# A change to a kernel

A Trainium2 kernel in raw Bass. Each change is traced through the code before it is run; then its result is given, and at the end why.

## The inputs

From the reference program:

~~~python
D_MODEL = 1024
BATCH = 1
SEQ = 256
DEPTH = 2
DEC_BATCH = 8
DEC_SEQ = 4
PAST_LEN = 256
PAGE_SIZE = 128
N_A_LAYERS = DEPTH // 2
N_B_LAYERS = DEPTH - N_A_LAYERS
GDN_DK = 128
GDN_DV = 128
GDN_HEADS = D_MODEL // GDN_DK
GDN_QK = GDN_HEADS * GDN_DK
GDN_VW = GDN_HEADS * GDN_DV
GDN_CONV_CH = 2 * GDN_QK + GDN_VW
GDN_IN = GDN_CONV_CH + GDN_VW + 2 * GDN_HEADS
CONV_W = 4
GDN_CHUNK = 64
DIFF_HEADS = 8
DIFF_DH = D_MODEL // (2 * DIFF_HEADS)
ROPE_THETA = 10000.0
Q_BLOCK = 128
N_GROUPS = 4
EXP_PER_GROUP = 8
N_EXPERTS = N_GROUPS * EXP_PER_GROUP
D_FF_EXPERT = 512
TOP_K = 2
MOE_BLOCK = 128
EPS = 1e-6
kernel_name = 'yoco_gdn_diffattn_hmoe_step'
F32 = jnp.float32
~~~

The reference program's inputs, by name, type and shape:

~~~text
x_prompt: float32 [1, 256, 1024]
x_sample: float32 [8, 4, 1024]
state_delta: float32 [1, 8, 8, 128, 128]
state_conv: float32 [1, 8, 3, 3072]
cache_k: float32 [20, 128, 8, 128]
cache_v: float32 [20, 128, 8, 128]
page_table: int32 [8, 2]
norm_a: float32 [1, 1024]
w_in_a: float32 [1, 1024, 4112]
conv_w_a: float32 [1, 4, 3072]
a_log: float32 [1, 8]
dt_bias: float32 [1, 8]
onorm_a: float32 [1, 128]
w_out_a: float32 [1, 1024, 1024]
kv_norm: float32 [1024]
w_kv: float32 [1024, 2048]
norm_b: float32 [1, 1024]
w_q_b: float32 [1, 1024, 1024]
lam_b: float32 [1, 4, 64]
subln_b: float32 [1, 128]
w_out_b: float32 [1, 1024, 1024]
norm_m: float32 [2, 1024]
w_rg: float32 [2, 1024, 4]
b_rg: float32 [2, 4]
w_re: float32 [2, 1024, 32]
b_re: float32 [2, 32]
w_gate_e: float32 [2, 32, 1024, 512]
w_up_e: float32 [2, 32, 1024, 512]
w_down_e: float32 [2, 32, 512, 1024]
final_norm: float32 [1024]
~~~

## The kernel

This version passes the check below. Parts that the changes do not touch are left out, as marked.

~~~python
import math
from contextlib import ExitStack
import numpy as np
import concourse.bass as bass
from concourse import mybir
F32 = mybir.dt.float32
U32 = mybir.dt.uint32
I32 = mybir.dt.int32
ACT = mybir.ActivationFunctionType
ALU = mybir.AluOpType
AX = mybir.AxisListType
D_MODEL = 1024
# ... lines 13 to 24 left out
DH = 64
N_GROUPS = 4
EXP_PER_GROUP = 8
N_EXPERTS = 32
D_FF_EXPERT = 512
TOP_K = 2
# ... lines 31 to 33 left out
T_ALL = SEQ + T_DEC
TILE_ROWS = [128, 128, T_DEC]
TOK_TILES = len(TILE_ROWS)
KT = D_MODEL // 128
FT = D_FF_EXPERT // 128
SLOTS = 64
MAIN_GROUPS = N_EXPERTS // 2
OVER_LEVELS = -(-T_ALL // SLOTS) - 1
OVER_GROUPS = -(-((TOP_K * T_ALL) // SLOTS - 1) // 2)
FAR = 1e30
NOWHERE = 1024.0
SLOT_COUNT = 10
SLOT_COLS = KT * D_FF_EXPERT
SBUF_START = 16512
def shape_constants():
# ... lines 49 to 55 left out
    c["lanes"] = np.tile(p, (128, 1))
# ... lines 57 to 96 left out
def gdn_phase(nc, m):
    ctx, sems = ExitStack(), []
    with ctx:
        def sb(name, shape, dt=F32):
            return ctx.enter_context(nc.sbuf_tensor(f"gdn_{name}", shape, dt))
# ... lines 102 to 104 left out
        NT, rows, H = TOK_TILES, TILE_ROWS, HEADS
        at = [slice(128 * t, 128 * t + rows[t]) for t in range(NT)]
        resid, ident, ones = m["resid"], m["ident"], m["ones"]
# ... lines 108 to 147 left out
        ss = sb("ss", [128, NT])
# ... lines 149 to 345 left out
        def _(pool):
            P = nc.gpsimd
# ... lines 348 to 381 left out
        def _(act):
# ... lines 383 to 408 left out
            def silu_z(p):
                z = ozT[:, 2 * p:2 * p + 2, :]
                act.wait_ge(s["z_kept"], 2 * p + 2)
                A.activation(z, z, ACT.Silu).then_inc(s["zs_made"], 1)
            def silu_qkv(p, a):
# ... lines 414 to 416 left out
                A.activation(qkv[:, a, :, 0:SEQ], acc[:, a, :, 0:SEQ], ACT.Silu).then_inc(s["silued"], 1)
                A.activation(qkv[:, a, :, SEQ:].rearrange("p s (b c) -> p s b c", c=DEC_SEQ),
                             acc[:, a, :, DEC0:].rearrange("p s (b c) -> p s b c", c=DEC_STRIDE)[:, :, :, 0:DEC_SEQ], ACT.Silu).then_inc(s["silued"], 1)
# ... lines 420 to 424 left out
            def head_logs(p):
                for a in range(2):
# ... lines 427 to 429 left out
                    A.activation(osum[:, a, :], YB[a][:, 0:T_ALL], ACT.Ln, scale=1.0 / DK, bias=small[:, 0:1]).then_inc(s["olog"], 1)
            def roots(p):
                act.wait_ge(s["logs2"], 4 * p + 4)
                for a in range(2):
                    A.activation(rn[:, a], rn[:, a], ACT.Exp, scale=-0.5).then_inc(s["roots2"], 1)
            def head_roots(p):
                act.wait_ge(s["olog"], 2 * p + 2)
                A.activation(osum[:], osum[:], ACT.Exp, scale=-0.5).then_inc(s["oroot"], 1)
            def decays(p):
# ... lines 439 to 442 left out
                for a in range(2):
                    if a == 0:
                        act.wait_ge(s["rows_in"], 32 * p + 32)
# ... lines 446 to 448 left out
            def turned(p):
                for a in range(2):
# ... lines 451 to 454 left out
                    for t in range(2):
                        kt, vt = YB[a][:, 256 * t:256 * t + 128], YB[a][:, 256 * t + 128:256 * t + 256]
                        A.activation(vb[:, a, t, :], vt, ACT.Copy, scale=beta[:, t, h:h + 1]).then_inc(s["kv_kept"], 1)
                        A.activation(kg[:, a, t, :], kt, ACT.Copy, scale=beG[:, t, h:h + 1]).then_inc(s["kv_kept"], 1)
                        A.activation(kd[:, a, t, :], kt, ACT.Copy, scale=eL[:, t, h:h + 1]).then_inc(s["kv_kept"], 1)
                act.wait_ge(s["kv_T"], 3 * p + 3)
                for a in range(2):
                    h = 2 * p + a
                    kt, vt = CB[0][0:T_DEC, 256 * a:256 * a + 128], CB[0][0:T_DEC, 256 * a + 128:256 * a + 256]
                    for dst, src, by in ((vb, vt, beta), (kg, kt, beG), (kd, kt, eL)):
                        A.activation(dst[0:T_DEC, a, 2, :], src, ACT.Copy, scale=by[0:T_DEC, 2, h:h + 1]).then_inc(s["kv_kept"], 1)
# ... lines 466 to 546 left out
        def _(dve):
            V = nc.vector
            n_links = [0]
            def link(ins):
                n_links[0] += 1
                ins.then_inc(s["v"], 1)
                dve.wait_ge(s["v"], n_links[0])
            V.memset(idle, 0.0).then_inc(s["idle_set"], 1)
            link(V.memset(small[:], EPS))
            V.memset(ss[:], 1.0).then_inc(s["squares"], 1)
# ... lines 557 to 561 left out
            for t in range(NT):
                for j in range(2):
                    dve.wait_ge(s["xT_made"], 2 * t + (j + 1 if t < 2 else 2))
                    bank, w = (PB, NB, YB)[t], rows[t]
                    V.tensor_tensor(xT[:, 4 * j:4 * j + 4, at[t]], bank[j][:, 0:4 * w].rearrange("p (k r) -> p k r", k=4),
                                    gain[:, 4 * j:4 * j + 4].unsqueeze(2).broadcast_to([128, 4, w]), ALU.mult).then_inc(s["xT_kept"], 1)
            dve.wait_ge(s["roots"], 1)
            link(V.reciprocal(ss[:, :], ss[:, :]))
            for t in range(NT):
                r = rows[t]
                V.tensor_scalar(rdiag[0:r, at[t]], ident[0:r, 0:r], ss[0:r, t:t + 1], None, ALU.mult).then_inc(s["diag_made"], 1)
            dve.wait_ge(s["rstd_made"], 1)
            dve.wait_ge(s["xT_kept"], 6)
# ... lines 575 to 617 left out
            def conv(p, i):
# ... lines 619 to 621 left out
                if p:
                    dve.wait_ge(s["silued"], 4 * (p - 1) + 2 * a + 2)
# ... lines 624 to 630 left out
            def squares(p, a):
                dve.wait_ge(s["silued"], 4 * p + 2 * a + 2)
                V.tensor_tensor(qk2[:, a], qkv[:, a, 0:2, :], qkv[:, a, 0:2, :], ALU.mult).then_inc(s["squares2"], 1)
            def normed(p):
# ... lines 635 to 637 left out
                dve.wait_ge(s["rows_in"], 32 * p + 32)
# ... lines 639 to 642 left out
            def decays(p):
                dve.wait_ge(s["rows_in"], 32 * p + 32)
# ... lines 645 to 819 left out
        def _(pe):
# ... lines 821 to 827 left out
            for t in range(NT):
# ... lines 829 to 832 left out
                for k in range(KT):
                    last = T.transpose(bank[k // 4][:, r * (k % 4):r * (k % 4) + r], xv[:, k, :], ident[0:r, 0:r])
                    if k % 4 == 3:
                        last.then_inc(s["xT_made"], 1)
# ... lines 837 to 843 left out
            def project(p, i, lo=0, hi=KT):
                a, j = UNITS[i]
                if p == 0 and i == 0:
                    pe.wait_ge(s["xT_kept"], 5 if lo == 0 else 6)
# ... lines 848 to 1139 left out
def attn_phase(nc, m):
    ctx, sems = ExitStack(), []
    with ctx:
        def sb(name, shape, dt=F32):
            return ctx.enter_context(nc.sbuf_tensor(f"at_{name}", shape, dt))
# ... lines 1145 to 1147 left out
        NT, rows, H = TOK_TILES, TILE_ROWS, HEADS
        at = [slice(128 * t, 128 * t + rows[t]) for t in range(NT)]
        resid, ident, ones = m["resid"], m["ident"], m["ones"]
        ss = sb("ss", [128, NT])
        rstd = sb("rstd", [128, NT])
# ... lines 1153 to 1162 left out
        Pu = sb("P", [128, 2, SCORES * 2])
# ... lines 1164 to 1166 left out
        P = sb("sP", [128, T_ALL])
# ... lines 1168 to 1203 left out
        def _(sp):
            m["attn_weights"](sp, (4, 5), slot_in)
            def keys(pair, b):
                for i in range(N_PAGES):
                    page = sp.value_load(pages[0:1, 4 * pair + 2 * b + i:4 * pair + 2 * b + i + 1], min_val=0, max_val=N_PHYS - 1)
                    sp.dma_start(Kc[:, b, i, :], caches[0][:, bass.ds(page, 1), :].rearrange("s o n -> s (o n)")).then_inc((s["K0_in"], s["K1_in"])[b], 16)
            def values(pair):
                for b in range(2):
                    for i in range(N_PAGES):
                        page = sp.value_load(pages[0:1, 4 * pair + 2 * b + i:4 * pair + 2 * b + i + 1], min_val=0, max_val=N_PHYS - 1)
                        sp.dma_start(Vc[:, b, i, :], caches[1][:, bass.ds(page, 1), :].rearrange("s o n -> s (o n)")).then_inc(s["V_in"], 16)
# ... lines 1215 to 1256 left out
        def _(act):
            A = nc.scalar
            act.wait_ge(s["squares"], 1)
            for t in range(NT):
                r = rows[t]
                A.activation(sq[0:r, :], resid[0:r, t, :], ACT.Square, accum_out=ss[0:r, t:t + 1]).then_inc(s["squares"], 1)
                act.wait_ge(s["squares"], t + 2)
            A.activation(rstd[:, :], ss[:, :], ACT.Sqrt, scale=1.0 / D_MODEL, bias=m["eps"][:, 0:1]).then_inc(s["roots"], 1)
# ... lines 1265 to 1267 left out
            act.wait_ge(s["inverse"], 1)
            def v_kept(half, t, made):
                act.wait_ge(s["kv_made"], made)
                src = vbanks[t] if t < 2 else few
                A.activation(v_t[0:rows[t], t, 512 * half:512 * half + 512], src[0:rows[t], :], ACT.Copy, scale=rstd[0:rows[t], t:t + 1]).then_inc(s["kv_kept"], 1)
# ... lines 1273 to 1287 left out
            def sample_exp(pair):
                act.wait_ge(s["S_kept"], pair + 1)
                A.activation(P[:, :], P[:, :], ACT.Exp, bias=mx[:, 1:2], scale=DH ** -0.5, accum_out=sm[:, 0:1]).then_inc(s["S_exp"], 1)
# ... lines 1291 to 1294 left out
            def head_exp(i, u):
                act.wait_ge(s["sc_kept"], 2 * i + u + 1)
                for t in range(2):
                    for c in range(2):
                        lo = SCORES * c + 128 * t
                        n = 128 * (t + 1)
                        A.activation(Pu[:, u, lo:lo + n], Pu[:, u, lo:lo + n], ACT.Exp, bias=mxu[:, u, 2 * t + c:2 * t + c + 1],
                                     scale=DH ** -0.5, accum_out=smu[:, u, 2 * t + c:2 * t + c + 1]).then_inc(s["sc_exp"], 1)
# ... lines 1303 to 1305 left out
            def head_out(i, u):
# ... lines 1307 to 1310 left out
                for t in range(2):
                    A.activation(o_junk[:, t, :], V_bank[:, 256 * u + 128 * t:256 * u + 128 * t + 128], ACT.Square, accum_out=o_ss[:, t, h:h + 1]).then_inc(s["on_sq"], 1)
# ... lines 1313 to 1319 left out
            for i in range(STEPS):
# ... lines 1321 to 1335 left out
                else:
                    act.wait_ge(s["od_sum"], 1)
                    A.activation(rot[:, 0:256], S_bank[:, 0:256], ACT.Ln, scale=1.0 / DK, bias=m["eps"][:, 0:1]).then_inc(s["od_log"], 1)
                    act.wait_ge(s["od_log"], 1)
                    A.activation(rot[:, 0:256], rot[:, 0:256], ACT.Exp, scale=-0.5).then_inc(s["od_root"], 1)
# ... lines 1341 to 1343 left out
            A.activation(o_ss[:, :, :], o_ss[:, :, :], ACT.Ln, scale=1.0 / DK, bias=m["eps"][:, 0:1]).then_inc(s["on_log"], 1)
            act.wait_ge(s["on_log"], 1)
            A.activation(o_ss[:, :, :], o_ss[:, :, :], ACT.Exp, scale=-0.5).then_inc(s["on_root"], 1)
            for t in range(2):
                for j in range(2):
                    act.wait_ge(s["onT_made"], 2 * t + j + 1)
                    A.activation(oT[:, 4 * j:4 * j + 4, at[t]], B[2 * t + j][:, :].rearrange("p (h r) -> p h r", h=4), ACT.Copy, scale=subln[:, 0:1]).then_inc(s["onT_kept"], 1)
        @block.vector
        def _(dve):
            V = nc.vector
            st = {"n": 0}
            def link(ins):
                st["n"] += 1
                ins.then_inc(s["v"], 1)
                dve.wait_ge(s["v"], st["n"])
            V.memset(ss[:], 1.0).then_inc(s["squares"], 1)
            dve.wait_ge(m["attn_in"], 16 * 5)
            for x in range(2):
                for t in range(NT):
                    for j in range(2 if t < 2 else 1):
                        dve.wait_ge(s["xT_made"], 2 * t + j + 1)
                        w = 4 if t < 2 else KT
                        V.tensor_tensor(XK[:, x, 4 * j:4 * j + w, at[t]], B[2 * t + j][:, 0:w * rows[t]].rearrange("p (k r) -> p k r", k=w),
                                        gains[:, x, 4 * j:4 * j + w].unsqueeze(2).broadcast_to([128, w, rows[t]]), ALU.mult).then_inc(s["xT_kept"], 1)
# ... lines 1368 to 1371 left out
            dve.wait_ge(s["roots"], 1)
            V.reciprocal(rstd[:, :], rstd[:, :]).then_inc(s["inverse"], 1)
            dve.wait_ge(s["inverse"], 1)
            for a, b in ((cosr, m["cos"]), (sinr, m["sin"])):
                V.tensor_tensor(a[:], b, rstd[:, :].unsqueeze(2).broadcast_to([128, NT, DH // 2]), ALU.mult).then_inc(s["turns_made"], 1)
# ... lines 1377 to 1435 left out
            def sample_weights(pair):
# ... lines 1437 to 1439 left out
                V.tensor_scalar(P[:, :], P[:, :], sm[:, 1:2], None, ALU.mult).then_inc(s["a_made"], 1)
# ... lines 1441 to 1511 left out
            for g in range(4):
                V.tensor_tensor(resid[0:T_DEC, 2, 256 * g:256 * g + 256], resid[0:T_DEC, 2, 256 * g:256 * g + 256], B[4][32 * g:32 * g + 32, 0:256], ALU.add).then_inc(s["out_kept"], 1)
            for t in range(2):
                for j in range(2):
                    dve.wait_ge(s["out_made"], 2 * t + j + 2)
                    V.tensor_tensor(resid[:, t, 512 * j:512 * j + 512], resid[:, t, 512 * j:512 * j + 512], out_banks[2 * t + j][:, :], ALU.add).then_inc(s["out_kept"], 1)
            dve.wait_ge(s["out_kept"], 8)
        @block.tensor
        def _(pe):
            T = nc.tensor
            for t in range(NT):
                xv = resid[0:rows[t], t, :].rearrange("p (c k) -> p k c", k=KT)
                for k in range(KT):
                    bank, col = (B[2 * t + k // 4], 128 * (k % 4)) if t < 2 else (B[4], T_DEC * k)
                    last = T.transpose(bank[:, col:col + rows[t]], xv[:, k, :], ident[0:rows[t], 0:rows[t]])
                    if k % 4 == 3 and t < 2 or k == KT - 1:
                        last.then_inc(s["xT_made"], 1)
            def project(half, j):
                pe.wait_ge(slot_in[3 * half + j], 16)
                for t in range(2):
                    if half:
                        pe.wait_ge((s["rotated"], s["kv_kept"], s["q_rotated"])[j], t + 1)
                    elif j < 2:
                        pe.wait_ge(s["xT_kept"], ((2, 4), (5, 10))[j][t])
# ... lines 1536 to 1590 left out
            def sample_turned(pair):
# ... lines 1592 to 1594 left out
                T.matmul(S_bank[0:T_DEC, 416:480], P[:, 256:T_ALL], m["halves"][:, :], start=True, stop=True).then_inc(s["aT_made"], 1)
# ... lines 1596 to 1711 left out
def moe_phase(nc, m, layer):
    ctx, sems = ExitStack(), []
    with ctx:
        def sb(name, shape, dt=F32):
            return ctx.enter_context(nc.sbuf_tensor(f"moe{layer}_{name}", shape, dt))
        def pb(name, shape, dt=F32):
            return ctx.enter_context(nc.psum_tensor(f"moe{layer}_{name}", shape, dt))
        def sem(name):
            sems.append(nc.alloc_semaphore(f"moe{layer}_{name}"))
            return sems[-1]
        NT, rows = TOK_TILES, TILE_ROWS
        at = [slice(128 * t, 128 * t + rows[t]) for t in range(NT)]
# ... lines 1724 to 1731 stand in the diff
        logits = sb("logits", [128, NT, N_GROUPS + N_EXPERTS])
        gmax = sb("gmax", [128, NT])
        gexp = sb("gexp", [128, NT, N_GROUPS])
        gsum = sb("gsum", [128, NT])
        gpick = sb("gpick", [128, NT, N_GROUPS])
        gbest = sb("gbest", [128, NT])
        masked = sb("masked", [128, NT, N_EXPERTS])
        etmp = sb("etmp", [128, NT, N_EXPERTS])
        ebest = sb("ebest", [128, NT])
        top = sb("top", [128, TOP_K, NT])
        oneh = sb("oneh", [128, TOP_K, NT, N_EXPERTS])
        both = sb("both", [128, NT, N_EXPERTS])
        ktmp = sb("ktmp", [128, TOP_K, NT, N_EXPERTS])
# ... lines 1745 to 1755 left out
        pos0 = sb("pos0", [128, NT, 2])
# ... lines 1757 to 1764 left out
        oge = sb("oge", [128, TOP_K, NT, OVER_GROUPS + 1])
        olow = sb("olow", [128, TOP_K, NT])
        colhot_o = sb("colhot_o", [128, TOP_K, NT, OVER_GROUPS])
        entry_o = sb("entry_o", [128, TOP_K, NT, 2, OVER_GROUPS])
        gcol_o = sb("gcol_o", [128, TOP_K, NT, OVER_GROUPS])
        table_o = sb("table_o", [128, 2, OVER_GROUPS], U32)
        ovalf = sb("ovalf", [1, 2 * OVER_GROUPS + 2])
        ngf = sb("ngf", [1, 4])
        steer = sb("steer", [1, 2 * OVER_GROUPS + 2], I32)
        rows_in = sb("rows_in", [128, 1], U32)
        y_sb = sb("y_sb", [128, D_MODEL])
# ... lines 1776 to 1787 stand in the diff
        ps_x = pb("ps_x", [128, 2, 4, 128])
        ps_gate = pb("ps_gate", [128, D_FF_EXPERT])
        ps_up = pb("ps_up", [128, D_FF_EXPERT])
        ps_hid = pb("ps_hid", [128, FT, 128])
        ps_y = pb("ps_y", [128, 2, 512])
        ps_tab = pb("ps_tab", [128, 512])
        ps_xT = [ps_x, ps_y[:].rearrange("p a (k r) -> p a k r", k=4), ps_gate[:, 0:KT * T_DEC].rearrange("p (a k r) -> p a k r", a=2, k=4)]
        WIDE = 80
        ps_log = ps_hid[:, 0:NT, 0:N_GROUPS + N_EXPERTS]
        ps_rank = ps_up[:, 0:NT * N_EXPERTS].rearrange("p (a e) -> p a e", a=NT)
        ps_count = ps_tab[:, 64:64 + N_EXPERTS]
        ps_over = ps_tab[:, 128:128 + 2 * OVER_GROUPS]
        flat_hid = ps_hid[:].rearrange("p k r -> p (k r)")
        flat_x = [ps_x[:, n].rearrange("p k r -> p (k r)") for n in range(2)]
        ps_sum = [flat_x[0], flat_x[1], ps_tab, flat_hid, ps_up]
        ps_sum_last = [flat_x[1], ps_tab, ps_gate, flat_hid, flat_x[0], ps_up]
# ... lines 1804 to 1810 stand in the diff
        def strided(x):
# ... lines 1812 to 1818 stand in the diff
        slot_in, slot_in_b = m["slot_in"][layer], m["slot_in_b"][layer]
        half_used = [s["gate_half"], s["up_half"], s["y_half"]]
        HALF = SLOT_COLS // 2
        xn_dram = m["xn_dram"]
        W = m["expert_views"][layer]
        LAST = MAIN_GROUPS - 1
        WHOLE = (12, 72)
        def fill_b(p):
            return 16 * len([q for q in range(p % SLOT_COUNT, p + 1, SLOT_COUNT) if not WHOLE[0] <= q < WHOLE[1]])
        def fill(p):
            return 16 * (p // SLOT_COUNT + 1)
# ... lines 1830 to 1845 stand in the diff
                ahead = 0 if turns is None else turns * 5
                for half, done, landed in ((0, half_used[n], slot_in), (1, used[n], slot_in_b)):
                    sp.wait_ge(done, ahead + before + 1)
                    for e in range(2):
                        slot = (p + e) % SLOT_COUNT
                        expert = slice(2 * g + e, 2 * g + e + 1) if turns is None else bass.ds(turns * 10 + (2 * g + e), 1)
                        sp.dma_start(slots[:, slot:slot + 1, HALF * half:HALF * half + HALF], W[i // 2][:, expert, HALF * half:HALF * half + HALF]).then_inc(landed[slot], 16)
            def load_whole(p, turns):
                g, i = divmod(p, 6)
                before, n = divmod(p - SLOT_COUNT, 6)[0], ((p - SLOT_COUNT) % 6) // 2
                sp.wait_ge(used[n], turns * 5 + (before + 1))
                for e in range(2):
                    slot = (p + e) % SLOT_COUNT
                    sp.dma_start(slots[:, slot:slot + 1, :], W[i // 2][:, bass.ds(turns * 10 + (2 * g + e), 1), :]).then_inc(slot_in[slot], 16)
# ... lines 1860 to 1865 left out
            for h in range(2):
                for e in range(2):
                    slot = (94 + e) % SLOT_COUNT
                    if h == 0:
                        sp.wait_ge(used[(94 + e - SLOT_COUNT) % 6 // 2], (94 + e - SLOT_COUNT) // 6 + 1)
# ... lines 1871 to 1879 left out
            with sp.If(extra > 0):
# ... lines 1881 to 1884 left out
                with sp.Fori(0, extra) as o:
                    for i in range(6):
                        expert = sp.value_load(steer[0:1, bass.ds(o * 2 + (1 + i % 2), 1)], min_val=0, max_val=N_EXPERTS - 1)
                        sp.wait_ge(used[i // 2], o + MAIN_GROUPS)
                        for half, landed in ((0, slot_in), (1, slot_in_b)):
                            sp.dma_start(slots[:, i:i + 1, HALF * half:HALF * half + HALF], W[i // 2][:, bass.ds(expert, 1), HALF * half:HALF * half + HALF]).then_inc(landed[i], 16)
                sp.wait_ge(s["over_done"], 1)
                if layer == 0:
                    m["attn_weights"](sp, range(4), [s["reloaded"]] * 4)
                    sp.wait_ge(s["reloaded"], 64)
        @block.gpsimd
        def _(pool):
            P = nc.gpsimd
# ... lines 1898 to 1921 stand in the diff
            pool.wait_ge(s["over_ready"], 1)
            extra = pool.value_load(steer[0:1, 0:1], min_val=0, max_val=OVER_GROUPS)
            with pool.If(extra > 0):
                pool.wait_ge(s["over_ready"], 1)
                with pool.Fori(0, extra) as o:
                    gather(o + MAIN_GROUPS, table_o[:, 0, bass.ds(o, 1)])
        @block.scalar
        def _(act):
            A = nc.scalar
# ... lines 1931 to 1943 stand in the diff
            A.activation(ratio[:], ratio[:], ACT.Exp).then_inc(s["texped"], 1)
            def first_rows_kept():
                act.wait_ge(s["gx_T"], 1)
                for k in range(4, KT):
                    last = A.activation(xgT[:, k, :], ps_x[:, 1, k - 4, :], ACT.Copy, scale=norm_T[:, k:k + 1])
                last.then_inc(s["gx1_kept"], 1)
            def rows_scaled(g):
                for n in range(2):
                    act.wait_ge(*((s["gx_half"], g), (s["gx_T"], g + 1))[n])
                    for k in range(4 * n, 4 * n + 4):
                        last = A.activation(xgT[:, k, :], xgT[:, k, :], ACT.Copy, scale=norm_T[:, k:k + 1])
# ... lines 1955 to 1961 stand in the diff
            def kept(g):
                act.wait_ge(s["y_made"], g + 1)
                A.copy(y_sb[:, 512:1024], ps_y[:, 1]).then_inc(s["y1_kept"], 1)
            first_rows_kept()
            silu(0)
# ... lines 1967 to 1986 left out
        def _(dve):
            V = nc.vector
            n = [0]
            def link(ins):
                n[0] += 1
                ins.then_inc(s["v"], 1)
                dve.wait_ge(s["v"], n[0])
            V.memset(ss[:], 1.0).then_inc(s["ss_cleared"], 1)
            link(V.memset(logits[:], 0.0))
            for t in range(NT):
# ... lines 1997 to 2003 stand in the diff
            dve.wait_ge(m["router_in"][layer], 16 * 5)
            dve.wait_ge(s["logits_made"], NT)
            for t in range(NT):
                r = rows[t]
                V.scalar_tensor_tensor(logits[0:r, t, :], ps_log[0:r, t, :], rstd[0:r, t:t + 1], b_router[0:r, :], ALU.mult, ALU.add).then_inc(s["logits_kept"], 1)
            dve.wait_ge(s["logits_kept"], NT)
# ... lines 2010 to 2022 left out
            for k in range(TOP_K):
# ... lines 2024 to 2027 left out
                link(V.tensor_tensor(oneh[:, k], etmp[:], bc(ebest[:], N_EXPERTS), ALU.is_equal))
                if k == 0:
                    link(V.scalar_tensor_tensor(masked[:], oneh[:, k], -3.0 * FAR, masked[:], ALU.mult, ALU.add))
            V.tensor_tensor(both[:], oneh[:, 0], oneh[:, 1], ALU.add).then_inc(s["hots"], 1)
            V.tensor_tensor(gexp[:], lg, bc(gmax[:], N_GROUPS), ALU.subtract).then_inc(s["gdiff"], 1)
            V.tensor_tensor(ratio[:], top[:, 1, :], top[:, 0, :], ALU.subtract).then_inc(s["tdiff"], 1)
            link(V.tensor_reduce(colhot[:], oneh[:].rearrange("p k a (g e) -> p (k a) g e", e=2), AX.X, ALU.add))
            for k in range(TOP_K):
                for j in range(2):
                    V.tensor_tensor(entry[:, k, :, j, :], colhot[:, k], bc(m["token_no"][:, k, j, :], MAIN_GROUPS), ALU.mult)
            dve.wait_ge(s["ranked"], 1)
# ... lines 2039 to 2045 stand in the diff
            link(V.tensor_tensor(ktmp[:], oneh[:], lane[:].unsqueeze(1).broadcast_to([128, TOP_K, NT, N_EXPERTS]), ALU.mult))
            link(V.tensor_reduce(lpos[:], ktmp[:], AX.X, ALU.add))
            for k in range(TOP_K):
                for t in range(NT):
                    last = V.tensor_scalar(place[:, k, t, :], m["lanes"][:, :], lpos[:, k, t:t + 1], None, ALU.is_equal)
                last.then_inc(s["placed"], 1)
            V.tensor_copy(rank[:], ps_rank)
            dve.wait_ge(s["gexped"], 1)
            dve.wait_ge(s["texped"], 1)
# ... lines 2055 to 2086 left out
                        V.tensor_scalar(place_o[:, k, t, :], m["lanes"][:, :], olow[:, k, t:t + 1], None, ALU.is_equal)
# ... lines 2088 to 2099 left out
            def first_rows_kept():
                dve.wait_ge(s["first_T"], 1)
                V.tensor_tensor(xgT[:, 0:4, :], ps_x[:, 0], norm_T[:, 0:4].unsqueeze(2).broadcast_to([128, 4, 128]), ALU.mult).then_inc(s["gx0_kept"], 1)
# ... lines 2103 to 2107 left out
            def rows_turned(g):
                dve.wait_ge(s["gathered"], g * 16)
                blocks_turned(xgT, xgv, slice(0, 4)).then_inc(s["gx_half"], 1)
                blocks_turned(xgT, xgv, slice(4, KT)).then_inc(s["gx_T"], 1)
            def hid_turned(g):
                dve.wait_ge(s["hidden"], g + 1)
                blocks_turned(hidT, hidv, slice(0, FT)).then_inc(s["hid_kept"], 1)
# ... lines 2115 to 2121 stand in the diff
            def selection(g, first, where, weights):
                if not first:
                    dve.wait_ge(s["sel_T"], g)
                V.tensor_copy(gcur[:], weights).then_inc(s["gcur_made"], 1)
                dve.wait_ge(s["gcur_made"], g + 1)
                for k in range(TOP_K):
                    for t in range(NT):
                        last = V.tensor_scalar(place[:, k, t, :], m["lanes"][:, :], where[:, k, t:t + 1], gcur[:, k, t:t + 1], ALU.is_equal, ALU.mult)
# ... lines 2130 to 2132 left out
            def kept(g, made):
                dve.wait_ge(made, g + 1)
                V.tensor_copy(y_sb[:, 0:512], ps_y[:, 0]).then_inc(s["y0_kept"], 1)
# ... lines 2136 to 2171 left out
            V.tensor_copy(y_sb[:, 0:512], ps_y[:, 0]).then_inc(s["y0_kept"], 1)
# ... lines 2173 to 2184 left out
            with dve.If(extra > 0):
# ... lines 2186 to 2195 left out
                dve.sem_inc(s["over_done"], 1)
        @block.tensor
        def _(pe):
            T = nc.tensor
            def transposes(t):
                xv = resid[0:rows[t], t, :].rearrange("p (c k) -> p k c", k=KT)
                for k in range(KT):
                    last = T.transpose(ps_xT[t][:, k // 4, k % 4, 0:rows[t]], xv[:, k, :], ident[0:rows[t], 0:rows[t]])
                    if k % 4 == 3:
                        last.then_inc(s["xT_made"], 1)
            def router(t):
                pe.wait_ge(s["xT_kept"], 2 * t + 2)
                if t == 0:
                    pe.wait_ge(s["folded"], 1)
                for k in range(KT):
                    last = T.matmul(ps_hid[0:rows[t], t, 0:WIDE], xrT[:, k, at[t]], m["router_flat"][:, 36 * k:36 * k + WIDE], start=(k == 0), stop=(k == KT - 1))
                last.then_inc(s["logits_made"], 1)
# ... lines 2213 to 2219 left out
            pe.wait_ge(s["xT_kept"], 2 * NT)
            keep_busy(26)
            pe.wait_ge(s["hots"], 1)
# ... lines 2223 to 2225 left out
            T.matmul(ps_rank[:, 2, :], ones[:, :], both[:, 1, :], start=False, stop=True).then_inc(s["ranked"], 1)
# ... lines 2227 to 2245 left out
            def first_hid_T():
                pe.wait_ge(s["hidden"], 1)
# ... lines 2248 to 2285 left out
            def gate_up(g, slot, filled):
                pe.wait_ge(s["silued"], g)
                stage(g, 0, ps_gate, slot, filled)
                pe.wait_ge(s["hidden"], g)
                if not (isinstance(g, int) and g == 1):
                    pe.wait_ge(s["summed"], g * 8 - 8)
                sel_T(g - 1, flat_hid)
                stage(g, 1, ps_up, slot, filled)
                outputs_kept(g - 1)
                for i in range(4):
                    combine(g - 1, i, ps_sum)
                pe.wait_ge(s["hidden"], g + 1)
                combine(g - 1, 4, ps_sum)
# ... lines 2299 to 2310 stand in the diff
            pe.wait_ge(s["placed"], TOP_K)
            for t in range(NT):
                for k in range(TOP_K):
                    last = T.matmul(ps_tab[:, 0:2 * MAIN_GROUPS], place[0:rows[t], k, t, :], entry[0:rows[t], k, t].rearrange("p a c -> p (a c)"),
                                    start=(k == 0 and t == 0), stop=(k == TOP_K - 1 and t == NT - 1))
            last.then_inc(s["tabbed"], 1)
            slot, filled = pieces(0)
            stage(0, 0, ps_gate, slot, filled)
            stage(0, 1, ps_up, slot, filled)
# ... lines 2320 to 2344 left out
            pe.wait_ge(s["silued"], MAIN_GROUPS)
# ... lines 2346 to 2384 left out
def final_phase(nc, m):
    ctx, sems = ExitStack(), []
    with ctx:
# ... lines 2388 to 2390 left out
        NT, rows = TOK_TILES, TILE_ROWS
        norm_b = ctx.enter_context(nc.sbuf_tensor("fin_norm", [128, D_MODEL], F32))
        sq = ctx.enter_context(nc.sbuf_tensor("fin_sq", [128, D_MODEL], F32))
        ss = ctx.enter_context(nc.sbuf_tensor("fin_ss", [128, NT], F32))
        cleared, squares, mean_made, roots, inverse, norm_in, normed, stored = (sem(n) for n in (
# ... lines 2396 to 2398 left out
        def _(sp):
            sp.dma_start(norm_b[:], m["final_norm"].rearrange("(a d) -> a d", a=1).broadcast_to([128, D_MODEL])).then_inc(norm_in, 16)
            for t in range(NT):
                sp.wait_ge(normed, t + 1)
                dst = m["y_prompt"][0, 128 * t:128 * t + 128, :] if t < 2 else m["y_sample"].rearrange("b l d -> (b l) d")
                sp.dma_start(dst, m["resid"][0:rows[t], t, :]).then_inc(stored, 16)
            sp.wait_ge(stored, 16 * NT)
        @block.scalar
        def _(act):
            act.wait_ge(cleared, 1)
            for t in range(NT):
                r = rows[t]
                nc.scalar.activation(sq[0:r, :], m["resid"][0:r, t, :], ACT.Square, accum_out=ss[0:r, t:t + 1]).then_inc(squares, 1)
                act.wait_ge(squares, t + 1)
            act.wait_ge(mean_made, 1)
            nc.scalar.activation(ss[:, :], ss[:, :], ACT.Sqrt).then_inc(roots, 1)
        @block.vector
        def _(dve):
            nc.vector.memset(ss[:], 1.0).then_inc(cleared, 1)
            dve.wait_ge(squares, NT)
            nc.vector.tensor_scalar(ss[:, :], ss[:, :], 1.0 / D_MODEL, EPS, ALU.mult, ALU.add).then_inc(mean_made, 1)
            dve.wait_ge(roots, 1)
            nc.vector.reciprocal(ss[:, :], ss[:, :]).then_inc(inverse, 1)
            dve.wait_ge(inverse, 1)
            dve.wait_ge(norm_in, 16)
            for t in range(NT):
                r = rows[t]
                nc.vector.scalar_tensor_tensor(m["resid"][0:r, t, :], m["resid"][0:r, t, :], ss[0:r, t:t + 1], norm_b[0:r, :],
                                               ALU.mult, ALU.mult).then_inc(normed, 1)
# ... lines 2428 to 2434 stand in the diff
            return ctx.enter_context(nc.sbuf_tensor(name, shape, F32))
        m["gdn_cols"] = {n: shapes[n] for n in DELTA_ONLY}
        shapes = {n: cols for n, cols in shapes.items() if n not in DELTA_ONLY}
        m["gdn_width"] = sum(m["gdn_cols"].values())
        m["width"] = width = sum(shapes.values())
        consts_at = SBUF_START + 4 * TOK_TILES * D_MODEL
        slots_at = (consts_at + 4 * width + 31) // 32 * 32
        m["slot_at"] = lambda n: slots_at + 4 * n * SLOT_COLS
        fenced = slots_at + 4 * 6 * SLOT_COLS
        sb("fence", [128, (fenced - nc.sbuf_base) // 4])
        inputs_cols = D_MODEL + KT * (N_GROUPS + N_EXPERTS) + KT + N_GROUPS + N_EXPERTS
        m["resid"] = nc.alloc_sbuf_tensor_at("resid", [128, TOK_TILES, D_MODEL], F32, offset=SBUF_START)
# ... lines 2447 to 2476 left out
        m["slot_in"] = [[ctx.enter_context(nc.semaphore(f"slot{n}_in_{i}")) for n in range(SLOT_COUNT)] for i in range(LAYERS)]
        m["slot_in_b"] = [[ctx.enter_context(nc.semaphore(f"slot{n}_in_b_{i}")) for n in range(SLOT_COUNT)] for i in range(LAYERS)]
        m["router_in"] = [ctx.enter_context(nc.semaphore(f"router_in_{i}")) for i in range(LAYERS)]
        def prefetch(eng, layer, pieces, halves=(0, 1)):
            for p in pieces:
                e = 2 * (p // 6) + p % 2
                for n in halves:
                    half, landed = slice(SLOT_COLS // 2 * n, SLOT_COLS // 2 * (n + 1)), (m["slot_in"], m["slot_in_b"])[n]
                    eng.dma_start(m["slots"][:, p:p + 1, half], m["expert_views"][layer][p % 6 // 2][:, e:e + 1, half]).then_inc(landed[layer][p], 16)
        def router_inputs(eng, layer):
            done = m["router_in"][layer]
            eng.dma_start(m["norm_col"], m["norm_m"][layer].rearrange("(p t) -> p t", t=KT)).then_inc(done, 16)
            eng.dma_start(m["w_router"][:, :, 0:N_GROUPS], m["w_rg"][layer].rearrange("(p t) n -> p t n", t=KT)).then_inc(done, 16)
            eng.dma_start(m["w_router"][:, :, N_GROUPS:], m["w_re"][layer].rearrange("(p t) n -> p t n", t=KT)).then_inc(done, 16)
            eng.dma_start(m["b_router"][:, 0:N_GROUPS], m["b_rg"][layer:layer + 1, :].broadcast_to([128, N_GROUPS])).then_inc(done, 16)
            eng.dma_start(m["b_router"][:, N_GROUPS:], m["b_re"][layer:layer + 1, :].broadcast_to([128, N_EXPERTS])).then_inc(done, 16)
# ... lines 2493 to 2537 left out
~~~

## The check

Each version is built for the chip and then run in the instruction-level simulator with its race detector on. The run must end, and the outputs must be finite and agree with the reference within bounds. A version can fail by a data race, a semaphore race, a deadlock, NaN or inf, wrong values, a read of memory that it has not written, or a refusal by the build. The simulator fills memory that was never written with NaN and refuses most reads of bytes that still belong to an earlier tile.

## Change 1, to the kernel above

~~~diff
--- before.py
+++ after.py
@@ -1724,8 +1724,9 @@
         resid, ident, ones = m["resid"], m["ident"], m["ones"]
         norm_b, w_router, norm_T, b_router = m["norm_row"], m["w_router"], m["norm_col"], m["b_router"]
         slots = m["slots"]
-        sb("late_slots", [128, SLOT_COUNT - 7, SLOT_COLS])
-        xn = sb("last_slot", [128, SLOT_COLS])[:, 0:NT * D_MODEL].rearrange("p (t d) -> p t d", t=NT)
+        sb("late_slots", [128, SLOT_COUNT - 6, SLOT_COLS])
+        low = sb("low", [128, SLOTS])
+        rcur = sb("rcur", [128, 1])
         xrT = sb("xrT", [128, KT, T_ALL])
         ss = sb("ss", [128, NT])
         rstd = sb("rstd", [128, NT])
@@ -1776,12 +1777,12 @@
         assert nc.sbuf_base <= m["phase_end"]
         place_o = y_sb[:, 0:TOP_K * NT * 128].rearrange("p (k t r) -> p k t r", k=TOP_K, t=NT)
         sel0 = y_sb[:, 0:NT * 128].rearrange("p (t r) -> p t r", t=NT)
-        low = y_sb[:, NT * 128:NT * 128 + SLOTS]
         BELOW = -1024.0
         xr_flat = xrT[:].rearrange("p k r -> p (k r)")
-        xg = xr_flat[:, 0:1024]
-        xgT = xr_flat[:, 1024:2048].rearrange("p (k r) -> p k r", k=KT)
-        obf = xr_flat[0:1, 2048:2048 + 2 * OVER_GROUPS * N_EXPERTS].rearrange("p (b e) -> p b e", e=N_EXPERTS)
+        xg_row = xr_flat[:, 0:D_MODEL + 1]
+        xg = xr_flat[:, 0:D_MODEL]
+        xgT = xr_flat[:, 1032:2056].rearrange("p (k r) -> p k r", k=KT)
+        obf = y_sb[0:1, 768:768 + 2 * OVER_GROUPS * N_EXPERTS].rearrange("p (b e) -> p b e", e=N_EXPERTS)
         selT = w_router.rearrange("p k n -> p (k n)")[:, 0:T_ALL]
         hid = norm_b[:, 0:512]
         hidT = norm_b[:, 512:1024].rearrange("p (k r) -> p k r", k=FT)
@@ -1804,7 +1805,7 @@
         LAST_SUMS = [(0, 0), (0, 1), (0, 2), (1, 2), (1, 0), (1, 1)]
         SUMS = [(h, t) for h in range(2) for t in range(2)]
         s = {n: sem(n) for n in (
-            "squares ss_cleared tail_cleared roots inverse normed xn_stored xT_made xT_kept folded logits_made logits_kept gdiff gexped tdiff texped hots ranked "
+            "squares ss_cleared roots inverse xn_stored r_kept xT_made xT_kept folded logits_made logits_kept gdiff gexped tdiff texped hots ranked "
             "sel0_made first_T placed tabbed table_ready v cleared waits_held in_copied gathered gx_half gx_T gx0_kept gx1_kept gate_made up_made y_made "
             "silued hidden hid_T hid_kept y0_kept y1_kept gcur_made parts_made sel_built sel_T sel_kept over_placed extras_made over_ready down_h0 down_h1 y_h0 "
             "sum_made summed over_done reloaded gate_half up_half y_half").split()}
@@ -1812,7 +1813,7 @@
             return x.rearrange("p (c k) -> p k c", k=KT)
         def by_tile(x):
             return x.rearrange("p (k c) -> p k c", k=KT)
-        xgv = by_tile(xg)
+        xgv = strided(xg)
         hidv = hid.rearrange("p (c k) -> p k c", k=FT)
         used = [s["gate_made"], s["up_made"], s["y_made"]]
         down_half = [s["down_h0"], s["down_h1"]]
@@ -1830,16 +1831,17 @@
         block = ctx.enter_context(nc.Block())
         @block.sync
         def _(sp):
+            for t in range(NT):
+                sp.dma_start(xn_dram[128 * t:128 * t + rows[t], 0:D_MODEL], resid[0:rows[t], t, :]).then_inc(s["xn_stored"], 16)
             if layer:
                 m["prefetch"](sp, layer, (4, 5))
+            m["prefetch"](sp, layer, (9,))
+            sp.wait_ge(s["inverse"], 1)
             for t in range(NT):
-                sp.wait_ge(s["normed"], t + 1)
-                sp.dma_start(xn_dram[128 * t:128 * t + rows[t], :], xn[0:rows[t], t, :]).then_inc(s["xn_stored"], 16)
+                sp.dma_start(xn_dram[128 * t:128 * t + rows[t], D_MODEL:D_MODEL + 1], rstd[0:rows[t], t:t + 1]).then_inc(s["xn_stored"], 16)
             if layer == 0:
                 m["attn_inputs"](sp)
-            sp.wait_ge(s["xn_stored"], 16 * NT)
-            sp.wait_ge(s["gx_T"], 1)
-            m["prefetch"](sp, layer, (9,))
+            sp.wait_ge(s["xn_stored"], 16 * 2 * NT)
             def load(p, turns=None):
                 g, i = divmod(p, 6)
                 before, n = divmod(p - SLOT_COUNT, 6)[0], ((p - SLOT_COUNT) % 6) // 2
@@ -1898,24 +1900,21 @@
             pool.wait_ge(m["router_in"][layer], 16 * 5)
             P.tensor_tensor(w_router[:, :, :], w_router[:, :, :], norm_T[:, :].unsqueeze(2).broadcast_to([128, KT, N_GROUPS + N_EXPERTS]), ALU.mult).then_inc(s["folded"], 1)
             pool.wait_ge(s["folded"], 1)
-            P.memset(xn[32:64, 2, :], 0.0).then_inc(s["tail_cleared"], 1)
-            pool.wait_ge(s["tail_cleared"], 1)
-            P.memset(xn[64:128, 2, :], 0.0).then_inc(s["tail_cleared"], 1)
-            pool.wait_ge(s["tail_cleared"], 2)
             pool.wait_ge(s["logits_made"], NT)
-            P.memset(xg, 0.0).then_inc(s["cleared"], 1)
+            P.memset(xg_row, 0.0).then_inc(s["cleared"], 1)
             pool.wait_ge(s["cleared"], 1)
-            pool.wait_ge(s["xn_stored"], 16 * NT)
+            pool.wait_ge(s["xn_stored"], 16 * 2 * NT)
             pool.wait_ge(s["table_ready"], 1)
             def gather(n, row):
-                if not isinstance(n, int) or n > 1:
-                    pool.wait_ge(s["gathered"], n * 16 - 16)
                 P.tensor_copy(rows_in[:, :], row).then_inc(s["in_copied"], 1)
                 pool.wait_ge(s["in_copied"], n)
                 pool.wait_ge(s["gx_T"], n)
                 pool.sem_inc(s["waits_held"], 1)
-                pool.indirect_dma_start(xg, None, xn_dram[:, :], bass.IndirectOffsetOnAxis(rows_in[:, :], 0),
+                pool.indirect_dma_start(xg_row, None, xn_dram[:, :], bass.IndirectOffsetOnAxis(rows_in[:, :], 0),
                                         bounds_check=T_ALL - 1, oob_is_err=False).then_inc(s["gathered"], 16)
+                pool.wait_ge(s["gathered"], n * 16)
+                pool.wait_ge(s["hidden"], n)
+                P.tensor_copy(rcur[:, :], xg_row[:, D_MODEL:D_MODEL + 1]).then_inc(s["r_kept"], 1)
             gather(1, table[:, 0, 1:2])
             with pool.Fori(2, MAIN_GROUPS) as n:
                 gather(n, table[:, 0, bass.ds(n, 1)])
@@ -1931,13 +1930,9 @@
             act.wait_ge(s["ss_cleared"], 1)
             for t in range(NT):
                 r = rows[t]
-                A.activation(xn[0:r, t, :], resid[0:r, t, :], ACT.Square, accum_out=ss[0:r, t:t + 1]).then_inc(s["squares"], 1)
+                A.activation(y_sb[0:r, :], resid[0:r, t, :], ACT.Square, accum_out=ss[0:r, t:t + 1]).then_inc(s["squares"], 1)
             act.wait_ge(s["squares"], NT)
             A.activation(rstd[:, :], ss[:, :], ACT.Sqrt, scale=1.0 / D_MODEL, bias=m["eps"][:, 0:1]).then_inc(s["roots"], 1)
-            act.wait_ge(s["inverse"], 1)
-            for t in range(NT):
-                r = rows[t]
-                A.activation(by_tile(xn[0:r, t, :]), strided(resid[0:r, t, :]), ACT.Copy, scale=rstd[0:r, t:t + 1]).then_inc(s["normed"], 1)
             act.wait_ge(s["gdiff"], 1)
             A.activation(gexp[:], gexp[:], ACT.Exp).then_inc(s["gexped"], 1)
             act.wait_ge(s["tdiff"], 1)
@@ -1955,7 +1950,11 @@
                     last.then_inc((s["gx0_kept"], s["gx1_kept"])[n], 1)
             def silu(g):
                 act.wait_ge(s["gate_made"], g + 1)
-                A.activation(hid, ps_gate[:], ACT.Silu).then_inc(s["silued"], 1)
+                if isinstance(g, int) and g == 0:
+                    A.activation(hid, ps_gate[:], ACT.Silu).then_inc(s["silued"], 1)
+                else:
+                    act.wait_ge(s["r_kept"], g)
+                    A.activation(hid, ps_gate[:], ACT.Silu, scale=rcur[:, 0:1]).then_inc(s["silued"], 1)
             def sel_kept(g, src):
                 act.wait_ge(s["sel_T"], g + 1)
                 A.copy(selT, src[:, 0:T_ALL]).then_inc(s["sel_kept"], 1)
@@ -1997,7 +1996,7 @@
                 for j in range(2):
                     dve.wait_ge(s["xT_made"], 2 * t + (j + 1 if t < 2 else 2))
                     V.tensor_copy(xrT[:, 4 * j:4 * j + 4, at[t]], ps_xT[t][:, j, :, 0:rows[t]]).then_inc(s["xT_kept"], 1)
-            link(V.tensor_scalar(low, m["lanes"][:, 0:SLOTS], BELOW, None, ALU.add))
+            link(V.tensor_scalar(low[:, :], m["lanes"][:, 0:SLOTS], BELOW, None, ALU.add))
             dve.wait_ge(s["roots"], 1)
             V.reciprocal(rstd[:, :], rstd[:, :]).then_inc(s["inverse"], 1)
             dve.wait_ge(s["inverse"], 1)
@@ -2039,7 +2038,7 @@
             link(V.scalar_tensor_tensor(pos0[:], ps_rank[:, :, 0:2], BELOW, both[:, :, 0:2], ALU.add, ALU.mult))
             for t in range(NT):
                 for e in range(2):
-                    last = V.tensor_scalar(sel0[:, t, SLOTS * e:SLOTS * e + SLOTS], low, pos0[:, t, e:e + 1], None, ALU.is_equal)
+                    last = V.tensor_scalar(sel0[:, t, SLOTS * e:SLOTS * e + SLOTS], low[:, :], pos0[:, t, e:e + 1], rstd[:, t:t + 1], ALU.is_equal, ALU.mult)
             last.then_inc(s["sel0_made"], 1)
             link(V.scalar_tensor_tensor(etmp[:], ps_rank, float(SLOTS), over_tiles(m["odd"][:, :], N_EXPERTS), ALU.is_ge, ALU.add))
             link(V.scalar_tensor_tensor(lane[:], etmp[:], float(SLOTS), ps_rank, ALU.mult, ALU.add))
@@ -2115,7 +2114,10 @@
             def hidden(g):
                 dve.wait_ge(s["up_made"], g + 1)
                 dve.wait_ge(s["silued"], g + 1)
-                V.tensor_tensor(hid, hid, ps_up[:], ALU.mult).then_inc(s["hidden"], 1)
+                if isinstance(g, int) and g == 0:
+                    V.tensor_tensor(hid, hid, ps_up[:], ALU.mult).then_inc(s["hidden"], 1)
+                else:
+                    V.scalar_tensor_tensor(hid, hid, rcur[:, 0:1], ps_up[:], ALU.mult, ALU.mult).then_inc(s["hidden"], 1)
             def first_turned():
                 dve.wait_ge(s["hid_T"], 1)
                 V.tensor_copy(hidT, ps_hid[:]).then_inc(s["hid_kept"], 1)
@@ -2299,12 +2301,10 @@
             def pieces(g):
                 whole = WHOLE[0] <= 6 * g < WHOLE[1]
                 return [(6 * g + i) % SLOT_COUNT for i in range(6)], ([fill(6 * g + i) for i in range(6)], None if whole else [fill_b(6 * g + i) for i in range(6)])
-            pe.wait_ge(s["normed"], NT)
-            pe.wait_ge(s["tail_cleared"], 2)
             pe.wait_ge(s["sel0_made"], 1)
             for k in range(KT):
                 for t in range(NT):
-                    last = T.matmul(ps_x[:, k // 4, k % 4, :], by_tile(xn[:, t, :])[:, k, :], sel0[:, t, :], start=(t == 0), stop=(t == NT - 1))
+                    last = T.matmul(ps_x[:, k // 4, k % 4, :], strided(resid[0:rows[t], t, :])[:, k, :], sel0[0:rows[t], t, :], start=(t == 0), stop=(t == NT - 1))
                 if k == 3:
                     last.then_inc(s["first_T"], 1)
             last.then_inc(s["gx_T"], 1)
@@ -2428,7 +2428,7 @@
     nc.clear_and_free_semaphores(sems)
     nc.all_engine_barrier(sem_only=True)
 def decoder_step(nc, m, shapes):
-    m["xn_dram"] = nc.dram_tensor("xn_rows", (T_ALL, D_MODEL), F32, kind="Internal").ap()
+    m["xn_dram"] = nc.dram_tensor("xn_rows", (T_ALL, D_MODEL + 1), F32, kind="Internal").ap()
     m["decay_rows"] = nc.dram_tensor("decay_rows", (2, HEADS, T_ALL), F32, kind="Internal").ap()
     with ExitStack() as ctx:
         def sb(name, shape):
~~~

### Trace

1. The diff in order, with T_ALL = 288, NT = 3, rows 128/128/32, OVER_GROUPS = 4.
- Allocations: `late_slots` goes from 3 to 4 slots and `xn` (slot 9) disappears; `low` and `rcur` are new.
- Views: `low` leaves `y_sb`. `xg_row` is 1025 columns, `xgT` moves to 1032:2056, and `obf` moves to `y_sb[0:1, 768:1024]`.
- Semaphores: `tail_cleared` and `normed` go, `r_kept` comes. `xgv` becomes strided.
- SP: resid rows are stored first, slot 9 is prefetched early, then `rstd` columns are stored; the total is 96.
- Pool: the tail memsets go. The gather moves 1025 columns, waits, and copies column 1024 to `rcur`.
- ACT: the squares' junk output becomes `y_sb[0:r, :]`; the normalisation is removed; `silu` gets a scale.
- DVE: `low[:, :]`, `sel0` times `rstd`, and `hidden` times `rcur`.
- PE: the first gather reads `resid`. DRAM `xn_rows` gets 1025 columns.

2. Space. Before, 3 late slots plus one `last_slot` of SLOT_COLS; now 4 late slots. Growth is 64 columns (256 B) plus one small tensor. The left side of `nc.sbuf_base <= m["phase_end"]` cannot be formed from the printed lines. Growth is small, so the sum is skipped.

3. View bounds. `xr_flat` has 8·288 = 2304 columns. `xg_row` ends at 1025 and `xgT` at 2056, with no overlap. `obf` needs 2·4·32 = 256 columns, and 768+256 = 1024 fits `y_sb`. `place_o` ends at 2·3·128 = 768, so the two are disjoint.

4. Can `obf` be overwritten? ACT `kept(0)` writes `y_sb[:, 512:1024]` after `y_made` 1, which comes after `hidden(0)`. The lines using `obf` are left out, so their place against DVE's `hidden(0)` cannot be settled. `place_o` already shares columns 512:768 with the same writer. No verdict rests here.

5. Layout. The old `xn` held at k·128+c the value resid[c·8+k], read with `by_tile`. The new `strided(resid)[:, k, :]` reads c·8+k directly, the same element. The gathered row is in natural order and `xgv = strided(xg)` recovers k, c. `norm_T` is loaded as `(p t) -> p t`, which is feature 8p+k. The mapping is unchanged.

6. First group. `V.tensor_scalar(sel0..., low[:, :], pos0[...], rstd[:, t:t + 1], ALU.is_equal, ALU.mult)` gives one-hot times rstd. `dve.wait_ge(s["inverse"], 1)` precedes it, both pointer scalars are fp32, and `ss` was set to 1.0 on all partitions, so unused rows stay finite. PE reads `resid[0:rows[t], t, :]`, so for t = 2 it contracts 32 rows on both operands. The uncleared tail is no longer read, which makes the missing `tail_cleared` wait harmless. `sel0_made` covers the selection. Group 0 is normalised here, so its `silu` and `hidden` rightly omit `rcur`.

7. Stores to DRAM. Three resid DMAs and three rstd DMAs add 16 each to `xn_stored`; the waits use only the full 96, so partial completions cannot satisfy them. The rstd DMA follows `sp.wait_ge(s["inverse"], 1)`. Could resid be updated while its DMA reads it? The first combine follows stage 1, which needs gathered rows, and the pool gather follows the 96. That chain orders it.

8. Early prefetch of slot 9. The old waits protected readers of `xn`. No printed line uses `xn` any longer, so the early write has no conflict with it.

9. Pool, trip n = 1. `rows_in` copied, `in_copied` 1, `gx_T` 1 (first matmuls), gather, `gathered` 16, `hidden` 1, copy `rcur`, `r_kept` 1. `hidden(0)` needs only group 0, so the wait is reachable. ACT `silu(1)` waits `r_kept` 1 and DVE `hidden(1)` waits `silued` 2, so `rcur` is fresh for both. Trip n = 2: its `rcur` copy waits `hidden` 2, after both readers of the old value. Trip n = 15 waits `hidden` 15, produced by group 14. Overflow n = 16+o waits `hidden` 16+o, from the preceding group. No cycle appears.

10. Does the gather of trip 2 overwrite column 1024 while the `rcur` copy of trip 1 reads it? The next `tensor_copy` to `rows_in` follows it on Pool, and `in_copied` 2 is waited for. The Trainium skill ("GPSIMD Engine Reference") says each core starts instruction N+1 once its share of N is finished, and completion needs all eight cores. `in_copied` 2 therefore covers the copy. The dropped `gathered` (n-1)·16 wait is replaced by the n·16 wait after the DMA.

11. Arithmetic of later groups. Gate is silu(r·g) and the product is hid·r·up, which matches normalised rows. `scalar_tensor_tensor` has one PSUM tensor input, `ps_up`, and one SBUF one, `hid`, which is legal. Missing table rows leave column 1024 at zero or an old finite value, since `P.memset(xg_row, 0.0)` covers it.

12. ACT squares. The old line wrote `xn[0:r, t, :]`, three disjoint regions. The new line is `A.activation(y_sb[0:r, :], resid[0:r, t, :], ACT.Square, accum_out=...)`. Trip t = 0 writes partitions 0:128, columns 0:1024; t = 1 writes the same bytes; t = 2 writes partitions 0:32 of them. Is there a wait between? The loop body has only the activation with `.then_inc(s["squares"], 1)`; `act.wait_ge(s["squares"], NT)` stands after the loop. Nothing waits for write 0 before write 1.

13. Does ACT's order close that? The skill's ScalarE queue is strict FIFO, which is issue order; its VectorE page measures a ScalarE accumulator result read stale by the next operation without a semaphore. The Trainium skill does not say that two overlapping ACT writes complete in order. The printed loops that reuse one scratch both wait each trip: attention has `act.wait_ge(s["squares"], t + 2)` and the final phase has `act.wait_ge(squares, t + 1)`. The old MoE loop needed none, since its outputs were disjoint. The junk values are never read, so values are unaffected, but the overlapping writes are unordered by any semaphore.

14. Later users of `y_sb` are safe from ACT: DVE writes `sel0` after `roots`, which follows `squares` NT.

15. Weighing. The repeated unfenced write of `y_sb` occurs on every run, in the first MoE layer, before gathering begins. The only other open place is `obf`, whose users are left out, and a fault there would also be a race. Values, counts and waits otherwise hold. The forecast is a data race reported on `y_sb` between consecutive Square activations; the doubt is whether the detector accepts same-engine write order.

Verdict before the run: it fails with a data race (chance of passing: 36 in 100).

### Result

The version was refused by the build.

~~~text
ValueError: Your last dimension for xn_rows ap.ap=[[1025, 128]] isn't contiguous! This results in O(n) DMAs for 1 element each. Fix or silence with `dma_start(..., allow_slow_non_contiguous=True)` or `with nc.allow_non_contiguous_dma(reason=...)`, which add [1, 1] padding
  line 2535, in kernel: decoder_step(nc, aps, {n: a.shape[1] for n, a in tables.items()})
  line 2512, in decoder_step: moe_phase(nc, m, 0)
  line 1832, in moe_phase: @block.sync
  line 1841, in _: sp.dma_start(xn_dram[128 * t:128 * t + rows[t], D_MODEL:D_MODEL + 1], rstd[0:rows[t], t:t + 1]).then_inc(s["xn_stored"], 16)
~~~

## Trying a fix

The build refuses the store of `rstd` on line 1841. Its `xn_rows` side, `xn_dram[128 * t:128 * t + rows[t], D_MODEL:D_MODEL + 1]`, is one column of a table whose rows are now 1025 wide. The one-element dimension drops out and leaves `[[1025, 128]]`: 128 single elements, 1025 apart, as the last dimension. Change 1 set this off with that store. Silencing the check would leave the pattern as it is, so a repair has to end both sides in a contiguous run. Rows of 1026 columns allow a two-column store from `rstd[0:rows[t], t:t + 2]`, with the row's own factor first. The last tile then needs a fourth, written column, which `ss` and `rstd` of width NT + 1 supply through their existing whole-tensor operations. The gather's destination must match the 1026 columns. No other printed DMA of this change stores a single column.

~~~diff
--- before.py
+++ after.py
@@ -1729,6 +1729,6 @@
         rcur = sb("rcur", [128, 1])
         xrT = sb("xrT", [128, KT, T_ALL])
-        ss = sb("ss", [128, NT])
-        rstd = sb("rstd", [128, NT])
+        ss = sb("ss", [128, NT + 1])
+        rstd = sb("rstd", [128, NT + 1])
         logits = sb("logits", [128, NT, N_GROUPS + N_EXPERTS])
         gmax = sb("gmax", [128, NT])
@@ -1780,5 +1780,5 @@
         BELOW = -1024.0
         xr_flat = xrT[:].rearrange("p k r -> p (k r)")
-        xg_row = xr_flat[:, 0:D_MODEL + 1]
+        xg_row = xr_flat[:, 0:D_MODEL + 2]
         xg = xr_flat[:, 0:D_MODEL]
         xgT = xr_flat[:, 1032:2056].rearrange("p (k r) -> p k r", k=KT)
@@ -1839,5 +1839,5 @@
             sp.wait_ge(s["inverse"], 1)
             for t in range(NT):
-                sp.dma_start(xn_dram[128 * t:128 * t + rows[t], D_MODEL:D_MODEL + 1], rstd[0:rows[t], t:t + 1]).then_inc(s["xn_stored"], 16)
+                sp.dma_start(xn_dram[128 * t:128 * t + rows[t], D_MODEL:D_MODEL + 2], rstd[0:rows[t], t:t + 2]).then_inc(s["xn_stored"], 16)
             if layer == 0:
                 m["attn_inputs"](sp)
@@ -2429,5 +2429,5 @@
     nc.all_engine_barrier(sem_only=True)
 def decoder_step(nc, m, shapes):
-    m["xn_dram"] = nc.dram_tensor("xn_rows", (T_ALL, D_MODEL + 1), F32, kind="Internal").ap()
+    m["xn_dram"] = nc.dram_tensor("xn_rows", (T_ALL, D_MODEL + 2), F32, kind="Internal").ap()
     m["decay_rows"] = nc.dram_tensor("decay_rows", (2, HEADS, T_ALL), F32, kind="Internal").ap()
     with ExitStack() as ctx:
~~~

Both sides of the store now end in two adjacent elements, and the fourth column is written by `memset`, Sqrt and reciprocal before `inverse` 1. `xg_row` ends at 1026, below `xgT` at 1032, and the store count stays 96. Space grows by at most two small columns. A left-out line that uses all of `ss` or `rstd` could mismatch. The larger risks were hidden by the refusal: the three Square writes into `y_sb` without a wait between them, and the moved `obf`. Chance of passing: 57 in 100.

The patched version failed with a data race.

~~~text
RaceCondition: Single-core race (core 0)
WRITE(moe0_y_sb) without proper synchronization with prior op WRITE(moe0_y_sb) which is Activation instruction #293, but this WRITE is only synchronized with Activation instructions through #292.
Prior Instruction I-3958 : ACT Activation wait:S[moe0_ss_cleared]>=1 out=[dt.float32@moe0_y_sb_set:[[1024, 128], [1, 1024]], dt.float32@moe0_ss_set:[[4, 128], [1, 1]]] in=[dt.float32@resid_49_set:[[3072, 128], [1, 1024]], 0, 1, 0] func=ActivationFunctionType.Square  update:S[moe0_squares]++1
Current Instruction I-3959 : ACT Activation out=[dt.float32@moe0_y_sb_set:[[1024, 128], [1, 1024]], dt.float32@moe0_ss_set+1:[[4, 128], [1, 1]]] in=[dt.float32@resid_49_set+1024:[[3072, 128], [1, 1024]], 0, 1, 0] func=ActivationFunctionType.Square  update:S[moe0_squares]++1
~~~

### A second try, on top of the first

The run shows the first fault gone: the version builds, and the race that the refusal hid now appears, the one steps 12 and 13 of the trace found. Activation I-3959, the Square of trip t = 1, writes `moe0_y_sb` over `[[1024, 128], [1, 1024]]`, the bytes that I-3958 wrote in trip t = 0. I-3958 adds 1 to `moe0_squares`, but I-3959 carries no wait, so it is synchronised only through #292 while the earlier write is #293. Change 1 brought this about by replacing the disjoint outputs `xn[0:r, t, :]` with one `y_sb[0:r, :]`. Trip t = 2 repeats the slip over partitions 0:32. Each trip has to end with a wait for its own increment, t + 1, as in `final_phase`. No tile-wide scratch is then needed, and both layers share the line.

~~~diff
--- before.py
+++ after.py
@@ -1932,4 +1932,5 @@
                 r = rows[t]
                 A.activation(y_sb[0:r, :], resid[0:r, t, :], ACT.Square, accum_out=ss[0:r, t:t + 1]).then_inc(s["squares"], 1)
+                act.wait_ge(s["squares"], t + 1)
             act.wait_ge(s["squares"], NT)
             A.activation(rstd[:, :], ss[:, :], ACT.Sqrt, scale=1.0 / D_MODEL, bias=m["eps"][:, 0:1]).then_inc(s["roots"], 1)
~~~

Only the three Square activations increment `squares` in the MoE phase, so the counts 1, 2 and 3 are each reached by the instruction just issued, and no deadlock arises. Every write of `y_sb` then follows the completion of the one before. The wait for NT after the loop stays true. What remains is `obf` in `y_sb[0:1, 768:1024]`, whose users are left out and might meet the write of `kept(0)`, and the `rcur` handshake, which checks out on the printed lines. Chance of passing: 73 in 100.

The patched version passed the check.

The passing run confirms the two patches together; the patched version was not run on a chip. The store now ends in two adjacent elements, which the build accepts, and the added wait orders the overlapping Square writes. The first patch meets the builder's check without changing the shape of the transfer much: the three stores still move 288 short runs, one per row. The first try's "a repair has to end both sides in a contiguous run" is too strict, since the message also offers a permission that pads the pattern with `[1, 1]`. "Every write of `y_sb`" is too wide: the added wait orders only the three Square writes. "Only the three Square activations increment `squares`" holds for printed lines; others are left out.

## Why change 1 failed

The rule comes from the message: in a raw Bass kernel like this one the build refuses a DMA access pattern whose last dimension is strided like this column, unless the permission that the message names is given. The Trainium skill's DMA page ("DMA: Bandwidth & Descriptors") gives the reason: a strided last dimension lowers to one descriptor per element. Before the change, the printed stores to `xn_rows` moved whole rows. Nothing about the values stored was at fault.

The first try showed a second rule: the detector wants a semaphore wait or an explicit drain between overlapping writes of two ScalarE activations, though one engine issues both. The disjoint regions of `xn` had needed none.

On a chip. The build refuses this version, so no program exists and nothing reaches a chip.

The trace in hindsight. Step 7 went wrong by omission. It counted the increments of the three resid and three `rstd` stores correctly to 96, and ordered the `rstd` stores after `inverse`, but it never formed the access pattern of `D_MODEL:D_MODEL + 1` in a 1025-column tensor. It took a DMA with sound waits for one that the builder accepts. The slice and the new shape `(T_ALL, D_MODEL + 1)` are both printed.

Steps 12 and 13 named the overlapping `A.activation(y_sb[0:r, :], ...)` writes. The first try bears them out: once the build went through, the detector reported that race, and the patched version waits in each trip. It also settles the doubt of step 15, whether the detector accepts same-engine write order: here it does not. Step 15 still ranked this fault first without asking whether each new DMA would build. Its sentence that the only other open place is `obf` is false, since the `rstd` column store was open too, so its forecast named the fault that stood behind the refusal.

To carry over. When a change adds a DMA of a single column of a wider row-major DRAM tensor, write out its step and count pairs before its semaphores: a last dimension strided like this column is refused here unless `allow_slow_non_contiguous=True` or the surrounding permission is given. When disjoint outputs become one scratch, look for a wait between its writes, even on one engine.
